# A change to a kernel

A Trainium2 kernel in raw Bass. Each change is traced through the code before it is run; then its result is given, and at the end why.

## The inputs

From the reference program:

~~~python
D_MODEL = 1024
BATCH = 1
SEQ = 512
DEPTH = 4
DEC_BATCH = 8
DEC_SEQ = 1
PAST_LEN = 4096
PAGE_SIZE = 128
N_MIXERS = 3
N_SCONV_LAYERS = (DEPTH + 2) // 3
N_RWKV_LAYERS = (DEPTH + 1) // 3
N_GLA_LAYERS = DEPTH // 3
CONV_W = 3
RMS_EPS = 1e-6
N_MOD = 6
RWKV_HEAD = 64
RWKV_HEADS = D_MODEL // RWKV_HEAD
RWKV_DECAY_LORA = 64
RWKV_A_LORA = 64
RWKV_GATE_LORA = 128
RWKV_GN_EPS = 64e-5
GLA_HEADS = 4
GLA_DK_TOTAL = D_MODEL // 2
GLA_DV_TOTAL = D_MODEL
GLA_DK = GLA_DK_TOTAL // GLA_HEADS
GLA_DV = GLA_DV_TOTAL // GLA_HEADS
GLA_GATE_RANK = 16
GLA_GATE_NORMALIZER = 16.0
GLA_CHUNK = 64
D_FF = ((8 * D_MODEL // 3 + 127) // 128) * 128
kernel_name = 'hybrid_sconv_rwkv7_gla_convffn_adaln_step'
~~~

The reference program's inputs, by name, type and shape:

~~~text
x_prompt: float32 [1, 512, 1024]
x_sample: float32 [8, 1, 1024]
state_conv_a: float32 [2, 8, 2, 1024]
state_shift_b: float32 [1, 8, 1024]
state_wkv_b: float32 [1, 8, 16, 64, 64]
state_gla_c: float32 [1, 8, 4, 128, 256]
state_conv_ffn: float32 [4, 8, 2, 2816]
c_prompt: float32 [1, 1024]
c_sample: float32 [8, 1024]
ada_w: float32 [4, 1024, 6144]
ada_b: float32 [4, 6144]
norm_g: float32 [4, 4, 1024]
sconv_w_in: float32 [2, 1024, 3072]
sconv_conv_w: float32 [2, 3, 1024]
sconv_w_out: float32 [2, 1024, 1024]
rwkv_mu: float32 [1, 6, 1024]
rwkv_w_rkv: float32 [1, 3, 1024, 1024]
rwkv_w0: float32 [1, 1024]
rwkv_w1: float32 [1, 1024, 64]
rwkv_w2: float32 [1, 64, 1024]
rwkv_a0: float32 [1, 1024]
rwkv_a1: float32 [1, 1024, 64]
rwkv_a2: float32 [1, 64, 1024]
rwkv_g1: float32 [1, 1024, 128]
rwkv_g2: float32 [1, 128, 1024]
rwkv_k_k: float32 [1, 1024]
rwkv_k_a: float32 [1, 1024]
rwkv_r_k: float32 [1, 16, 64]
rwkv_lnx_w: float32 [1, 1024]
rwkv_lnx_b: float32 [1, 1024]
rwkv_w_o: float32 [1, 1024, 1024]
gla_w_in: float32 [1, 1024, 3072]
gla_wa1: float32 [1, 1024, 16]
gla_wa2: float32 [1, 16, 512]
gla_ba: float32 [1, 512]
gla_onorm_g: float32 [1, 256]
gla_w_o: float32 [1, 1024, 1024]
ffn_w_up: float32 [4, 1024, 5632]
ffn_conv_w: float32 [4, 3, 2816]
ffn_conv_b: float32 [4, 2816]
ffn_w_down: float32 [4, 2816, 1024]
~~~

## The kernel

This version passes the check below. Parts that the changes do not touch are left out, as marked.

~~~python
import math
from contextlib import ExitStack
import concourse.bass as bass
from concourse import mybir
F32 = mybir.dt.float32
F32R = mybir.dt.float32r
ALU = mybir.AluOpType
ACT = mybir.ActivationFunctionType
AX = mybir.AxisListType
P = 128
D = 1024
TP = 512
NS = 8
T = TP + NS
HALF = T // 2
KT = D // P
DFF = 2816
FT = DFF // P
NSEQ = 1 + NS
MODT = 6 * KT
GT = 3 * KT
# ... lines 22 to 24 left out
HD = 64
NCH = TP // HD
# ... lines 27 to 29 left out
GH = 4
# ... lines 31 to 35 left out
NG = 4
TG = T // NG
SPAN = 3 * TG
# ... lines 39 to 43 left out
QUAD = 32
# ... lines 45 to 48 left out
def trunk_kernel(nc, A, O, depth):
    ctx = ExitStack()
    with ctx:
        cursor = [(nc.sbuf_base + 63) // 64 * 64]
        def at(name, shape, dt, offset):
            return nc.alloc_sbuf_tensor_at(name, shape, dt, offset=offset)
# ... lines 55 to 63 left out
        u_hi = sb("u_hi", [P, KT, T], F32R)
        u_lo = sb("u_lo", [P, KT, T], F32R)
        proj = at("proj", [P, KT, T], F32, u_off)
        big_off = cursor[0]
        hid_hi = sb("hid_hi", [P, FT, T], F32R)
        hid_lo = sb("hid_lo", [P, FT, T], F32R)
        w_raw_at = cursor[0]
        w_raw = sb("w_raw", [P, 2, KT, P])
# ... lines 72 to 75 left out
        vecs = sb("vecs", [P, 7 * P])
# ... lines 77 to 80 left out
        ident = sb("ident", [P, P])
        ones = sb("ones", [P, QUAD])
        eps_col = sb("eps_col", [P, 1])
        std_at = cursor[0]
        std = sb("std", [P, T])
        rstd = sb("rstd", [P, T])
# ... lines 87 to 94 left out
        s8 = sb("s8", [P, 1, KT, NS])
        pair_ones = sb("pair_ones", [P, P])
# ... lines 97 to 100 left out
        eps_gn = sb("eps_gn", [P, 1])
        sum_cols = sb("sum_cols", [P, 3 * QUAD - 1])
        tile_cols, head_cols = sum_cols[:, 0:2 * QUAD - 1], sum_cols[:, QUAD + 1:3 * QUAD - 1]
        warm = sb("warm", [P, 1])
# ... lines 105 to 107 left out
        end_decay = sb("end_decay", [P, 2, 4])
        assert cursor[0] <= nc.sbuf_usable_end, cursor[0]
        slab_bytes = KT * T * 4
# ... lines 111 to 114 left out
        rw_u, rw_r, rw_k = slab("rw_u", 2), slab("rw_r", 3), slab("rw_k", 4)
        rw_y, proj_b = rw_kk, rw_G
        gate_off = gate_at
        rw_v = at("rw_v", [P, KT, T], F32, gate_off)
        rw_d = at("rw_d", [P, KT, T], F32, gate_off)
# ... lines 120 to 126 stand in the diff
            return xf[:, m % 2, :] if m >= 5 * KT or m % 4 < 2 else xf2[:, m % 2, :]
# ... lines 128 to 139 stand in the diff
        for q in range(2):
            o = u_off + q * 8224
# ... lines 142 to 155 left out
        wkv_out = at("wkv_out", [P, KT, HD], F32, w_hi_at)
# ... lines 157 to 190 left out
        bank = [ctx.enter_context(nc.psum_tensor(f"bank{i}", [P, 512], F32)) for i in range(8)]
        tile_ps = [(bank[0], bank[1]), (bank[2], bank[3])]
        ss_ps = (bank[4], bank[5])
# ... lines 194 to 196 left out
        def sem(name):
            return ctx.enter_context(nc.semaphore(name))
# ... lines 199 to 204 left out
        w_loaded = [sem(f"w_loaded{i}") for i in range(2)]
# ... lines 206 to 208 left out
        tile_free = [sem(f"tile_free{i}") for i in range(2)]
# ... lines 210 to 242 left out
        dve_step = sem("dve_step")
# ... lines 244 to 270 left out
        srow_turned, srow_copied = sem("srow_turned"), sem("srow_copied")
        sstate_loaded, s_y_done, s_state_out = sem("sstate_loaded"), sem("s_y_done"), sem("s_state_out")
        scores_masked = sem("scores_masked")
        exp_done, bd_ready, keys_built = sem("exp_done"), sem("bd_ready"), sem("keys_built")
        sc_done, tok_done, tok_ready = sem("sc_done"), sem("tok_done"), sem("tok_ready")
        ct_ready, t1_mm, t1_ready, d_mm, mmt_ready = (sem("ct_ready"), sem("t1_mm"), sem("t1_ready"), sem("d_mm"),
                                                      sem("mmt_ready"))
# ... lines 278 to 286 stand in the diff
        pieces = []
        nrow = 0
# ... lines 289 to 314 left out
        def vec(name, i):
            c = col[name] + i
            return vecs[:, ds(c, 1)]
# ... lines 318 to 362 left out
        @block.sync
# ... lines 364 to 374 stand in the diff
                sp.dma_start(ada_raw[:, s, :], src.rearrange("p a c -> p (a c)")).then_inc(ada_loaded[s], 16)
            def load_ada_pair(a, l, c0, pair):
                for s in range(2):
                    load_ada(a + 2 * pair + s, s, l, (2 * pair + s) % KT, c0 + (2 * pair + s) // KT * ADA_W)
            def load_state(q, src):
                sp.wait_ge(st_turned, q + 1)
                sp.dma_start(st_in[0:2 * NS, q_par, :], src).then_inc(st_loaded[q_par], 16)
            w = A["ada_w"][0].rearrange("(k p) c -> p k c", p=P)
            for i in range(GT // PRO_T):
                if i == len(ada_pro):
                    sp.wait_ge(pro_mod_mm, 1)
                sp.dma_start(ada_pro[i % len(ada_pro)][:, :, :], w[:, :, i * PRO_T * P:(i + 1) * PRO_T * P])\
                  .then_inc(ada_pro_loaded[i], 16)
            sp.wait_ge(st_zeroed, 1)
            for p in plan:
# ... lines 390 to 404 left out
                elif p["kind"] == "rproj":
                    for k, src in enumerate((A["rwkv_w1"][j], A["rwkv_a1"][j], A["rwkv_g1"][j][:, 0:HD],
                                             A["rwkv_g1"][j][:, HD:2 * HD])):
# ... lines 408 to 414 stand in the diff
                            for e in range(2):
                                load_block(n0 + 4 + KT * i + 2 * it + e, e, w[:, :, ds((2 * it + e) * P, P)])
                            for e in range(2):
                                load_ada(a0 + KT * i + 2 * it + e, e, l, 2 * it + e, GT * P + i * ADA_W)
                    sp.wait_ge(block_done, n0 + 28 + 2)
                    sp.dma_start(lora2[:, 0, :], A["rwkv_w2"][j]).then_inc(lora_loaded, 16)
                    sp.dma_start(lora2[:, 1, :], A["rwkv_a2"][j]).then_inc(lora_loaded, 16)
                elif p["kind"] == "gproj":
# ... lines 423 to 425 left out
                    with sp.Fori(0, ADA_G) as g:
                        for i in range(KT // 2):
                            for e in range(2):
                                load_block(n0 + 2 + KT * g + 2 * i + e, e, w[:, :, ds((KT * g + 2 * i + e) * P, P)])
                            load_ada_pair(a0 + KT * g, l, GT * P + g * ADA_W, i)
                    sp.dma_start(wa2[:, :, :], A["gla_wa2"][0].rearrange("(i r) c -> r i c", i=2)).then_inc(wa2_loaded, 16)
                    st = A["state_gla_c"][0].rearrange("b h k v -> k (b h) v")
# ... lines 433 to 441 stand in the diff
                        for e in range(2):
                            load_block(n0 + 2 * it + e, e, w[:, :, ds((2 * it + e) * P, P)])
# ... lines 444 to 482 left out
        def _(pool):
# ... lines 484 to 542 left out
            for p in plan:
# ... lines 544 to 613 left out
                elif p["kind"] == "rwkv":
                    def masked(w, q, g, lvl):
                        if lvl:
                            pool.wait_ge(t1_mm, 10 * w + 2 * lvl + g - 1)
                        else:
                            pool.wait_ge(mmt_ready, 12 * w + g + 1)
# ... lines 620 to 627 left out
                    with pool.Fori(0, NCH) as c:
                        for q in range(2):
# ... lines 630 to 644 stand in the diff
                        for e in range(2):
# ... lines 646 to 667 left out
        def _(act):
# ... lines 669 to 731 left out
            for p in plan:
# ... lines 733 to 783 left out
                elif p["kind"] == "rproj":
                    act.wait_ge(shift_turned, 2)
                    act.activation(shift_rows[:, 0:512], bank[6][0:NSEQ, :], ACT.Copy)
                    act.activation(shift_rows[:, 512:D], bank[7][0:NSEQ, :], ACT.Copy).then_inc(urows_copied, 1)
                    act.wait_ge(urows_copied, 1)
                    act.dma_start(O["shift_b_prompt"][0], shift_rows[0:1, :]).then_inc(shift_out, 16)
                    act.dma_start(O["shift_b_sample"][0], shift_rows[1:NSEQ, :]).then_inc(shift_out, 16)
                    def mix_high(o):
# ... lines 792 to 797 left out
                            act.wait_ge(block_done, n0 + 4 + KT * (o - 4) + 2)
# ... lines 799 to 808 stand in the diff
                    lora_tile(n0, 0, t_lora[:, 0, :], ACT.Tanh)
                    mix_high(2)
                    half_of = lambda _n: n0 // 2 + 1
                    high(n0 + 2, 0)
# ... lines 813 to 822 stand in the diff
                            mix_high(4 + i)
# ... lines 824 to 826 left out
                        def proj_tile(it, e, ahead):
# ... lines 828 to 832 left out
                            dst = dst_slab[:, ds(2 * it + e, 1), :].rearrange("p a t -> p (a t)")
                            evacuate(None, e, n, dst).then_inc(tile_free[e], 1)
# ... lines 835 to 941 left out
                elif p["kind"] == "rwkv":
# ... lines 943 to 979 left out
                    for k in range(KT):
                        if k >= 2:
                            act.wait_ge(keys_ready, k - 1)
                        act.activation(tmp8[:, 4 + k % 2, :], rw_b[:, k, :], ACT.Identity,
                                       bias=one_less_ka[:, k:k + 1], scale=vec("rwkv_k_a", k)).then_inc(knorm_done, 1)
                    sample_rows_out(2)
                    def exponents(c, q):
                        src, b = rw_G[:, 4 * q:4 * q + 4, ds(HD * c, HD)], bd[q]
# ... lines 988 to 999 left out
                    def tokens_out(w):
                        for i, (n, bk) in enumerate(((2, 4), (0, 1), (1, 3))):
                            act.wait_ge(tok_done, 3 * w + i + 1)
                            act.activation(tok[:, :, n * HD:(n + 1) * HD],
                                           bank[bk][:, 0:4 * HD].rearrange("p (i t) -> p i t", i=4), ACT.Copy).then_inc(tok_ready, 1)
                    def scan_step(c, q, one_more, two_more):
                        w = 2 * c + q
                        for lvl in range(len(LEVELS)):
                            for g in range(2):
                                act.wait_ge(t1_mm, 10 * w + 2 * lvl + g + 1)
                                act.activation(t1[:, 2 * g:2 * g + 2, :],
                                               bank[2 * g][:, 0:2 * HD].rearrange("p (i t) -> p i t", i=2),
                                               ACT.Copy).then_inc(t1_ready, 1)
                            if lvl == 0:
                                act.wait_ge(rhs_mm, w + 1)
# ... lines 1015 to 1022 stand in the diff
                        act.wait_ge(y_mm, w + 1)
                        act.activation(rw_y[:, 4 * q:4 * q + 4, ds(HD * c, HD)],
                                       bank[6][:, 0:4 * HD].rearrange("p (i t) -> p i t", i=4), ACT.Copy)\
                           .then_inc(y_ready, 1)
# ... lines 1027 to 1032 left out
                    with act.Fori(0, NCH - 1) as c:
                        for q in range(2):
# ... lines 1035 to 1073 stand in the diff
                elif p["kind"] == "out":
                    act.activation(warm[:, :], eps_col[:, :], ACT.Sqrt)
                    def out_pair(it, final):
                        for e in range(2):
# ... lines 1078 to 1083 left out
                            dst = p["proj"][:, ds(2 * it + e, 1), :].rearrange("p a t -> p (a t)")
                            evacuate(None, e, n, dst).then_inc(tile_free[e], 1)
# ... lines 1086 to 1145 left out
        def _(pe):
# ... lines 1147 to 1185 left out
            def gemm(n, s, slot, xh, xl, k0, nk, start, stop, ready=None, width=P, mix=0):
                pe.wait_ge(hi_done, n + 1)
                for k in range(nk):
                    if ready is x_ready:
                        pe.wait_ge(x_ready[k % 2], (mix * KT + k) // 2 + 1)
                    elif ready is not None:
                        pe.wait_ge(ready[0], ready[1] + k + 1)
                    for i, x in enumerate((xh, xl)):
                        for half in range(2):
                            pe.matmul(tile_ps[slot][half][0:width, 0:HALF], w_hi[:, s, k, 0:width],
                                      x[:, k0 + k, half * HALF:(half + 1) * HALF],
                                      start=start and k == 0 and i == 0, stop=False)
                pe.wait_ge(lo_done, n + 3)
                for k in range(nk):
                    for half in range(2):
                        mm = pe.matmul(tile_ps[slot][half][0:width, 0:HALF], w_lo[:, s, k, 0:width],
                                       xh[:, k0 + k, half * HALF:(half + 1) * HALF], start=False, stop=stop and k == nk - 1)
                return mm.then_inc(block_done, 1)
# ... lines 1204 to 1240 left out
            def head_sums(out, k, squares):
                c0 = QUAD - 2 - 2 * k
                return group_sums(out, head_cols[:, c0:c0 + QUAD], squares, k == 0, k == KT - 1)
            def spread_rows(slot, c0, n):
                for g in range(NG):
                    out = tile_ps[slot][0][:, g * TG:(g + 1) * TG] if g < NG - 1 else tile_ps[slot][1][:, 0:TG]
                    m = P // n
                    for i in range(n):
                        c = g * QUAD + c0 + i
                        mm = pe.matmul(out[i * m:(i + 1) * m, :], ident[:, c:c + 1].to_broadcast([P, m]), rstd[:, 0:TG],
                                       start=True, stop=True)
                return mm
# ... lines 1253 to 1288 left out
            for p in plan:
# ... lines 1290 to 1323 left out
                elif p["kind"] == "rproj":
# ... lines 1325 to 1332 left out
                    for k in range(KT):
                        mm = pe.transpose(bank[6 + k // 4][0:NSEQ, (k % 4) * P:(k % 4 + 1) * P],
                                          rw_u[:, k, TP - 1:T], ident[:, :])
                    mm.then_inc(shift_turned, 1)
                    for o, (k, x) in enumerate(((0, (u_hi, u_lo)), (1, (xb_hi, xb_lo)), (2, (u_hi, u_lo)))):
# ... lines 1338 to 1344 stand in the diff
                        nb, tb = n0 + 4 + KT * i, t0 + 4 + KT * i
                        for it in range(KT // 2):
                            for e in range(2):
                                pe.wait_ge(tile_free[e], tb // 2 + it + 1)
# ... lines 1349 to 1352 left out
                elif p["kind"] == "gproj":
                    pe.wait_ge(mod_ready, ada_group(p))
                    for k in range(2):
                        pe.wait_ge(tile_free[k], t0 // 2 + 1)
# ... lines 1357 to 1469 left out
                elif p["kind"] == "rwkv":
# ... lines 1471 to 1502 left out
                    def both(out, left, right, start=True, stop=True):
                        for rs in heads:
                            mm = pe.matmul(out(rs), left(rs), right(rs), start=start, stop=stop)
                        return mm
# ... lines 1507 to 1526 left out
                    def scan_step(c, q):
# ... lines 1528 to 1592 left out
                        pe.wait_ge(st_updated, w + 2)
# ... lines 1594 to 1606 left out
                        turn_sample(j)
# ... lines 1608 to 1659 stand in the diff
                        for e in range(2):
                            pe.wait_ge(tile_free[e], t0 // 2 + it + 1)
                            gemm(n0 + 2 * it + e, e, e, xh, xl, 0, KT, True, True, (ready, r0) if e == 0 else None)
                elif p["kind"] == "up":
                    pe.wait_ge(std_done, p["norm"])
                    def hidden_tile(it, e, first=False):
                        q = q0 + 2 * it + e
                        turn_state(q, q0 // 2 + it, e)
                        if first:
                            pe.wait_ge(tile_free[0], t0 // 2 + 1)
                            pe.wait_ge(tile_free[1], t0 // 2 + 1)
# ... lines 1671 to 1708 left out
        def _(dve):
            step = [0]
            base = [0]
            def link(ins):
                step[0] += 1
                ins.then_inc(dve_step, 1)
                dve.wait_ge(dve_step, base[0] + step[0])
# ... lines 1716 to 1789 left out
            def spread_parts(slot):
                return ((slice(0, SPAN), tile_ps[slot][0][:, 0:SPAN]), (slice(SPAN, T), tile_ps[slot][1][:, 0:TG]))
# ... lines 1792 to 1794 left out
            for p in plan:
# ... lines 1796 to 1950 left out
                    def sample(b):
                        dve.wait_ge(gvb_mm, b + 1)
                        dve.wait_ge(gs_decayed, b + 1)
                        for hd in range(GH):
                            x = b * GH + hd
                            vb = bank[4 + hd // 2][:, (hd % 2) * GDV:(hd % 2 + 1) * GDV]
                            ins = dve.scalar_tensor_tensor(g_sS[:, x, :], vb, g_k[:, hd, TP + b:TP + b + 1],
                                                           g_sS[:, x, :], ALU.mult, ALU.add)
                        ins.then_inc(gs_ready, 1)
                        dve.wait_ge(gs_ready, b + 1)
                        dve.sem_inc(gvb_used, 1)
# ... lines 1962 to 1995 left out
                elif p["kind"] == "rwkv":
# ... lines 1997 to 2028 left out
                    def sample_state(c, j):
                        vs, W = ds(KT * c, KT), s_tmp[:, :, :]
                        S = s_state[:, vs, :]
                        dve.wait_ge(dve_step, base[0] + step[0])
                        if j == 0:
                            ins = dve.tensor_tensor(W, S, rows_of(3), ALU.mult)
                        elif j == 1:
                            ins = dve.tensor_reduce(s_vec[:, 6, vs], W, AX.X, ALU.add)
                        elif j == 2:
                            ins = dve.tensor_tensor(S, S, rows_of(5), ALU.mult)
                        elif j == 3:
                            ins = dve.tensor_tensor(W, cols_of(6, vs), rows_of(4), ALU.mult)
                        elif j in (4, 6):
                            ins = dve.tensor_tensor(S, S, W, ALU.add)
                        elif j == 5:
                            ins = dve.tensor_tensor(W, cols_of(2, vs), rows_of(1), ALU.mult)
                        elif j == 7:
                            ins = dve.tensor_tensor(W, S, rows_of(0), ALU.mult)
                        else:
                            ins = dve.tensor_reduce(s_vec[:, 7, vs], W, AX.X, ALU.add)
                        step[0] += 1
                        ins.then_inc(dve_step, 1)
# ... lines 2051 to 2053 left out
                    dve.sem_inc(st_updated, 2)
# ... lines 2055 to 2060 left out
                           .then_inc(keys_built, 1)
# ... lines 2062 to 2070 stand in the diff
                           .then_inc(scores_masked, 1)
                    def first_inverse(w, q):
                        lm = low_mask[:, :].unsqueeze(1).to_broadcast([P, 2, HD])
# ... lines 2074 to 2076 left out
                        for g in range(2):
# ... lines 2078 to 2081 left out
                            dve.tensor_tensor(mv, mv, idb, ALU.add).then_inc(mmt_ready, 1)
                    def scan_step(c, q, one_more, two_more):
                        w = 2 * c + q
                        for lvl in range(len(LEVELS)):
                            for g in range(2):
                                gs = slice(2 * g, 2 * g + 2)
                                dve.wait_ge(d_mm, 10 * w + 2 * lvl + g + 1)
                                dve.wait_ge(mmt_ready, 12 * w + 2 * lvl + g + 1)
                                dv = bank[2 * g + 1][:, 0:4 * HD].rearrange("p (i t) -> p i t", i=2)
                                lo = 0 if lvl < len(LEVELS) - 1 else HD
                                dve.tensor_tensor(mmt[:, gs, lo:2 * HD], mmt[:, gs, lo:2 * HD], dv[:, :, lo:2 * HD],
# ... lines 2093 to 2114 stand in the diff
                                                           end_decay[:, q, i:i + 1], st_end[:, i, :],
                                                           ALU.mult, ALU.add)
# ... lines 2117 to 2133 stand in the diff
                            scan_step(c, q, True, True)
                        assert step[0] == PER, step[0]
                    after_loop(b0, s0, PER, NCH - 1)
                    for q in range(2):
# ... lines 2138 to 2184 stand in the diff
                    with dve.Fori(0, p["iters"]) as it:
                        loop_steps(PER, it)
# ... lines 2187 to 2196 left out
                elif p["kind"] in ("out", "down"):
                    per = 1 if p["kind"] == "out" else 3
                    b, s, PER = base[0], step[0], 2
# ... lines 2200 to 2236 left out
    arrays, ins, outs = {}, {}, {}
# ... lines 2238 to 2240 left out
        ins[name] = nc.dram_tensor(f"in_{name}_dram", a.shape, F32, kind="ExternalInput").ap()
# ... lines 2242 to 2246 left out
~~~

## The check

Each version is built for the chip and then run in the instruction-level simulator with its race detector on. The run must end, and the outputs must be finite and agree with the reference within bounds. A version can fail by a data race, a semaphore race, a deadlock, NaN or inf, wrong values, a read of memory that it has not written, or a refusal by the build. The simulator fills memory that was never written with NaN and refuses most reads of bytes that still belong to an earlier tile.

## Change 1, to the kernel above

~~~diff
--- before.py
+++ after.py
@@ -120,7 +120,7 @@
         half_off = big_off + 5 * slab_bytes
         t_lora = at("t_lora", [HD, 2, T], F32, half_off)
         rw_ST = at("rw_ST", [P, KT, HD], F32, half_off)
-        t_g = at("t_g", [HD, 2, T], F32, half_off + 2 * T * 4)
+        t_g = at("t_g", [P, T], F32, half_off + 2 * T * 4)
         xf = at("xf", [P, 2, T], F32, std_at)
         xf2 = at("xf2", [P, 2, T], F32, big_off + 4 * slab_bytes)
         def mix_tile(m):
@@ -128,12 +128,13 @@
         lora2 = at("lora2", [HD, 2, D], F32, u_off + slab_bytes)
         gn_tmp = slab("gn_tmp", 0)
         gated_sb = at("gated_sb", [P, 2, T], F32, big_off + 4 * T * 4)
-        g2 = at("g2", [HD, 2, D], F32, big_off + 2 * slab_bytes)
+        g2 = at("g2", [P, D], F32, big_off + 2 * slab_bytes)
         tmp8 = at("tmp8", [P, KT, T], F32, u_off)
         s_state = at("s_state", [P, HD, HD], F32, u_off + slab_bytes)
         pad = [at(f"pad{i}", [P, KT * (P + 2)], F32, w_raw_at + 19456 + i * 4608) for i in range(2)]
         s_vec = at("s_vec", [P, 8, HD], F32, w_raw_at + 28672)
         s_tmp = at("s_tmp", [P, KT, HD], F32, w_raw_at + 30720)
+        bonus_ones = at("bonus_ones", [P, KT, P], F32, w_raw_at + 19456)
         SAMPLE_ROWS = ((0, rw_r), (2, rw_v), (5, rw_G), (3, rw_kk), (4, rw_b), (1, rw_k))
         PAD_BANKS = (7, 7, 7, 6, 6, 6)
         bd = []
@@ -278,9 +279,9 @@
         rhs_mm, rhs_ready, u_mm, uu_ready = sem("rhs_mm"), sem("rhs_ready"), sem("u_mm"), sem("uu_ready")
         y_mm, y_ready, st_mm, st_updated = sem("y_mm"), sem("y_ready"), sem("st_mm"), sem("st_updated")
         wkv_copied, wkv_out_done = sem("wkv_copied"), sem("wkv_out_done")
-        g2_loaded, mean_mm, centred, csq_done, var_mm, gstd_done, ynorm_done, r_scaled = (
+        g2_loaded, mean_mm, centred, csq_done, var_mm, gstd_done, ynorm_done, bonus_ready = (
             sem("g2_loaded"), sem("mean_mm"), sem("centred"), sem("csq_done"), sem("var_mm"), sem("gstd_done"),
-            sem("ynorm_done"), sem("r_scaled"))
+            sem("ynorm_done"), sem("bonus_ready"))
         rk_ready, bonus_mm, g_mm, gated, yhi_done, xy_ready = (sem("rk_ready"), sem("bonus_mm"), sem("g_mm"),
                                                                sem("gated"), sem("yhi_done"), sem("xy_ready"))
         col = {}
@@ -364,11 +365,11 @@
         def _(sp):
             for t in range(4):
                 sp.dma_start(x_rows[:, t, :], A["x_prompt"][0, t * P:(t + 1) * P, :]).then_inc(rows_loaded, 16)
-            def load_block(n, s, src):
+            def load_block(n, s, src, c0=0):
                 sp.wait_ge(lo_done, n + 1)
                 nk = src.shape[1]
                 m = src.shape[2]
-                sp.dma_start(w_raw[:, s, 0:nk, 0:m], src).then_inc(w_loaded[s], 16)
+                sp.dma_start(w_raw[:, s, 0:nk, c0:c0 + m], src).then_inc(w_loaded[s], 16)
             def load_ada(a, s, l, k, c0):
                 sp.wait_ge(ada_used, a + 1)
                 src = A["ada_w"][l].rearrange("(k p) c -> p k c", p=P)[:, ds(k, 1), ds(c0, ADA_W)]
@@ -408,7 +409,7 @@
                         if k == 2:
                             sp.wait_ge(block_done, n0 + 2)
                             sp.dma_start(shift_in[:, :], A["state_shift_b"][j]).then_inc(shift_loaded, 16)
-                        load_block(n0 + k, k % 2, src.rearrange("(k p) c -> p k c", p=P))
+                        load_block(n0 + k, k % 2, src.rearrange("(k p) c -> p k c", p=P), HD if k == 3 else 0)
                     for i in range(3):
                         w = A["rwkv_w_rkv"][j, i].rearrange("(k p) c -> p k c", p=P)
                         with sp.Fori(0, KT // 2) as it:
@@ -433,9 +434,15 @@
                     for half in range(2):
                         hs = slice(half * NS * GH // 2, (half + 1) * NS * GH // 2)
                         sp.dma_start(g_sS[:, hs, :], st[:, hs, :]).then_inc(gS_loaded, 16)
+                elif p["kind"] == "rwkv":
+                    sp.wait_ge(s_y_done, 1)
+                    sp.dma_start(O["wkv_b_sample"][0].rearrange("b h v k -> (b h) v k"), s_state[:, :, :])\
+                      .then_inc(s_state_out, 16)
+                    sp.wait_ge(wkv_copied, 1)
+                    for hh in range(2):
+                        sp.dma_start(O["wkv_b_prompt"][0, 0].rearrange("(j a) v k -> a v j k", a=2)[hh],
+                                     wkv_out[hh * HD:(hh + 1) * HD, :, :]).then_inc(wkv_out_done, 16)
                 elif p["kind"] == "out":
-                    if l % 3 == 1:
-                        sp.wait_ge(srow_turned, 8)
                     w = {0: A["sconv_w_out"][j], 1: A["rwkv_w_o"][j % 1], 2: A["gla_w_o"][j % 1]}[l % 3]
                     w = w.rearrange("(k p) c -> p k c", p=P)
                     with sp.Fori(0, p["iters"]) as it:
@@ -630,15 +637,15 @@
                             for lvl in range(len(LEVELS)):
                                 for g in range(2):
                                     masked(2 * c + q, q, g, lvl)
-                    for k in range(KT):
-                        pool.wait_ge(r_scaled, k + 1)
+                    pool.wait_ge(bd_ready, 2 * NCH)
+                    for k in range(KT):
                         pool.tensor_tensor(rw_r[:, k, :], rw_r[:, k, :], rw_k[:, k, :], ALU.mult).then_inc(rk_ready, 1)
                     pool.wait_ge(s_state_out, 16)
                     for k in range(KT):
                         if k == 7:
                             low(n0, n0 % 2)
                         pool.wait_ge(yhi_done, k + 1)
-                        pool.tensor_tensor(u_lo[:, k, :], gated_sb[:, k % 2, :], u_hi[:, k, :].bitcast(F32),
+                        pool.tensor_tensor(u_lo[:, k, 0:TP], gated_sb[:, k % 2, 0:TP], u_hi[:, k, 0:TP].bitcast(F32),
                                            ALU.subtract).then_inc(xy_ready, 1)
                 elif p["kind"] == "out":
                     with pool.Fori(0, p["iters"]) as it:
@@ -799,10 +806,10 @@
                         for k in range(KT):
                             act.wait_ge(mixed, KT * o + k + 1)
                             act.activation(hi[:, k, :], mix_tile(KT * o + k), ACT.Copy).then_inc(xhi_done, 1)
-                    def lora_tile(n, s, dst, func):
+                    def lora_tile(n, s, dst, func, rs=slice(0, HD)):
                         act.wait_ge(block_done, n + 3)
-                        act.activation(dst[:, 0:HALF], tile_ps[s][0][0:HD, 0:HALF], func)
-                        act.activation(dst[:, HALF:T], tile_ps[s][1][0:HD, 0:HALF], func).then_inc(tile_free[s], 1)
+                        act.activation(dst[:, 0:HALF], tile_ps[s][0][rs, 0:HALF], func)
+                        act.activation(dst[:, HALF:T], tile_ps[s][1][rs, 0:HALF], func).then_inc(tile_free[s], 1)
                     half_of = lambda _n: n0 // 2
                     mix_high(0)
                     mix_high(1)
@@ -813,10 +820,10 @@
                     lora_tile(n0 + 1, 1, t_lora[:, 1, :], ACT.Copy)
                     mix_high(3)
                     high(n0 + 3, 1)
-                    lora_tile(n0 + 2, 0, t_g[:, 0, :], ACT.Sigmoid)
+                    lora_tile(n0 + 2, 0, t_g[0:HD, :], ACT.Sigmoid)
                     half_of = lambda _n: n0 // 2 + 2
                     high(n0 + 4, 0)
-                    lora_tile(n0 + 3, 1, t_g[:, 1, :], ACT.Sigmoid)
+                    lora_tile(n0 + 3, 1, t_g[HD:P, :], ACT.Sigmoid, slice(HD, P))
                     act.wait_ge(shift_out, 32)
                     for i, dst_slab in enumerate((rw_r, rw_k, rw_v)):
                         if i < 2:
@@ -1015,8 +1022,13 @@
                                 act.activation(rhs_sb[:, :, :], bank[4][:, 0:4 * HD].rearrange("p (i t) -> p i t", i=4),
                                                ACT.Copy).then_inc(rhs_ready, 1)
                             if lvl == 1 and two_more:
-                                act.wait_ge(bd_ready, w + 1)
                                 exponents(c + 1, q)
+                            if not one_more and lvl < 4:
+                                for k in range(2 * lvl, 2 * lvl + 2):
+                                    ins = act.activation(bonus_ones[:, k, :], pair_ones[:, :], ACT.Copy,
+                                                         scale=vec("rwkv_r_k", k))
+                                if lvl == 3:
+                                    ins.then_inc(bonus_ready, 1)
                         act.wait_ge(u_mm, w + 1)
                         act.activation(uu[:, :, :], bank[5][:, 0:4 * HD].rearrange("p (i t) -> p i t", i=4), ACT.Copy)\
                            .then_inc(uu_ready, 1)
@@ -1035,39 +1047,29 @@
                             scan_step(c, q, True, True)
                     for q in range(2):
                         scan_step(NCH - 1, q, q == 0, False)
-                    act.dma_start(g2[:, :, :], A["rwkv_g2"][0].rearrange("(i r) c -> r i c", i=2)).then_inc(g2_loaded, 16)
-                    act.wait_ge(s_y_done, 1)
-                    act.dma_start(O["wkv_b_sample"][0].rearrange("b h v k -> (b h) v k"), s_state[:, :, :])\
-                       .then_inc(s_state_out, 16)
+                    act.dma_start(g2[:, :], A["rwkv_g2"][0]).then_inc(g2_loaded, 16)
+                    act.activation(warm[:, :], eps_col[:, :], ACT.Sqrt)
                     act.wait_ge(srow_turned, 7)
                     for hh in range(2):
                         rs = slice(hh * HD, (hh + 1) * HD)
                         ins = act.activation(rw_y[rs, :, TP:T],
-                                             bank[1][rs, 0:P].rearrange("p (b k a) -> p a k b", b=NS, a=2)[:, hh, :, :],
+                                             bank[6][rs, 0:P].rearrange("p (b k a) -> p a k b", b=NS, a=2)[:, hh, :, :],
                                              ACT.Copy)
                     ins.then_inc(srow_copied, 1)
                     act.wait_ge(srow_turned, 8)
-                    act.activation(wkv_out[:, :, :], bank[0][:, :].rearrange("p (i t) -> p i t", i=KT), ACT.Copy)\
+                    act.activation(wkv_out[:, :, :], bank[7][:, :].rearrange("p (i t) -> p i t", i=KT), ACT.Copy)\
                        .then_inc(wkv_copied, 1)
-                    act.wait_ge(wkv_copied, 1)
-                    for hh in range(2):
-                        rs = slice(hh * HD, (hh + 1) * HD)
-                        act.dma_start(O["wkv_b_prompt"][0, 0].rearrange("(j a) v k -> a v j k", a=2)[hh],
-                                      wkv_out[rs, :, :]).then_inc(wkv_out_done, 16)
-                    act.wait_ge(st_updated, 2 * NCH + 2)
-                    for k in range(KT):
-                        act.activation(rw_r[:, k, :], rw_r[:, k, :], ACT.Copy, scale=vec("rwkv_r_k", k))\
-                           .then_inc(r_scaled, 1)
-                        act.wait_ge(centred, k + 1)
+                    for k in range(KT):
+                        act.wait_ge(centred, max(k + 2, 3))
                         if k >= 2:
                             act.wait_ge(var_mm, k - 1)
                         act.activation(gn_tmp[:, k % 2, :], rw_y[:, k, :], ACT.Square).then_inc(csq_done, 1)
                     act.wait_ge(var_mm, KT)
-                    act.activation(std[:, 0:TG], bank[6][:, 0:TG], ACT.Sqrt, bias=eps_gn[:, 0:1], scale=1.0 / HD)\
+                    act.activation(std[:, 0:TG], bank[4][:, 0:TG], ACT.Sqrt, bias=eps_gn[:, 0:1], scale=1.0 / HD)\
                        .then_inc(gstd_done, 1)
                     for k in range(KT):
                         act.wait_ge(gated, k + 1)
-                        act.activation(u_hi[:, k, :], gated_sb[:, k % 2, :], ACT.Copy).then_inc(yhi_done, 1)
+                        act.activation(u_hi[:, k, 0:TP], gated_sb[:, k % 2, 0:TP], ACT.Copy).then_inc(yhi_done, 1)
                     act.wait_ge(wkv_out_done, 32)
                     half_of = lambda _n: n0 // 2
                     high(n0, n0 % 2)
@@ -1338,7 +1340,7 @@
                         pe.wait_ge(tile_free[k % 2], t0 // 2 + k // 2 + 1)
                         gemm(n0 + k, k % 2, k % 2, *x, 0, KT, True, True, x_ready, width=HD, mix=o)
                     pe.wait_ge(tile_free[1], t0 // 2 + 2)
-                    gemm(n0 + 3, 1, 1, u_hi, u_lo, 0, KT, True, True, width=HD)
+                    gemm(n0 + 3, 1, 1, u_hi, u_lo, 0, KT, True, True)
                     pe.wait_ge(urows_copied, 1)
                     for i in range(3):
                         x = (xb_hi, xb_lo) if i % 2 == 0 else (u_hi, u_lo)
@@ -1608,52 +1610,84 @@
                     for c in range(NCH):
                         for q in range(2):
                             scan_step(c, q)
+                    sample = lambda x: x[:, :, TP:T]
+                    def mean_of(k):
+                        if k >= 2:
+                            pe.wait_ge(centred, k - 1 + (k >= 4))
+                        pe.matmul(bank[k % 2][:, :], pair_ones[:, :], rw_y[:, k, 0:TP], start=True, stop=True)\
+                          .then_inc(mean_mm, 1)
+                    def bonus_of(k):
+                        pe.wait_ge(rk_ready, k + 1)
+                        if k >= 2:
+                            pe.wait_ge(ynorm_done, k - 1)
+                        pe.matmul(bank[2 + k % 2][:, :], bonus_ones[:, k, :], rw_r[:, k, 0:TP], start=True, stop=True)\
+                          .then_inc(bonus_mm, 1)
+                    def squares_of(k):
+                        pe.wait_ge(csq_done, k + 1)
+                        head_sums(bank[4], k, gn_tmp[:, k % 2, :]).then_inc(var_mm, 1)
+                    pe.wait_ge(mmt_ready, 24 * NCH)
+                    pe.wait_ge(y_ready, 2 * NCH + 1)
+                    pe.wait_ge(bonus_ready, 1)
+                    mean_of(0)
+                    mean_of(1)
                     pe.wait_ge(s_y_done, 1)
-                    pe.wait_ge(mmt_ready, 24 * NCH)
                     for rs in heads:
-                        mm = pe.matmul(bank[1][rs, 0:P], s_vec[:, 7, :], ident[:, :], start=True, stop=True)
+                        mm = pe.matmul(bank[6][rs, 0:P], s_vec[:, 7, :], ident[:, :], start=True, stop=True)
                     mm.then_inc(srow_turned, 1)
                     pe.wait_ge(st_updated, 2 * NCH + 2)
                     for k in range(KT):
-                        mm = both(lambda rs: bank[0][rs, k * HD:(k + 1) * HD], lambda rs: rw_ST[rs, k, :],
+                        mm = both(lambda rs: bank[7][rs, k * HD:(k + 1) * HD], lambda rs: rw_ST[rs, k, :],
                                   lambda rs: ident[rs, rs])
                     mm.then_inc(srow_turned, 1)
+                    bonus_of(0)
+                    pe.wait_ge(srow_copied, 7)
+                    pe.matmul(bank[5][:, 0:KT * NS], pair_ones[:, :], sample(rw_y), start=True, stop=True).then_inc(mean_mm, 1)
+                    bonus_of(1)
+                    for k in range(2, KT + 2):
+                        if k < KT:
+                            mean_of(k)
+                        squares_of(k - 2)
+                        if k < KT:
+                            bonus_of(k)
+                    for k in range(KT):
+                        mm = pe.matmul(bank[5][:, (KT + k) * NS:(KT + k + 1) * NS], bonus_ones[:, k, :], rw_r[:, k, TP:T],
+                                       start=True, stop=True)
+                    mm.then_inc(bonus_mm, 1)
+                    def spread_sample():
+                        for j in range(KT):
+                            for i in range(2):
+                                c = (NG - 1) * QUAD + 2 * j + i
+                                mm = pe.matmul(bank[4][i * HD:(i + 1) * HD, 256 + j * NS:256 + (j + 1) * NS],
+                                               ident[:, c:c + 1].to_broadcast([P, HD]), rstd[:, TP - SPAN:TG],
+                                               start=True, stop=True)
+                        mm.then_inc(var_mm, 1)
+                    def spread_tile(k):
+                        if k >= 2:
+                            pe.wait_ge(ynorm_done, max(KT, KT + k - 2))
+                        for g in range(NG):
+                            n = min(TG, TP - g * TG)
+                            for i in range(2):
+                                c = g * QUAD + 2 * k + i
+                                mm = pe.matmul(bank[k % 4][i * HD:(i + 1) * HD, g * TG:g * TG + n],
+                                               ident[:, c:c + 1].to_broadcast([P, HD]), rstd[:, 0:n],
+                                               start=True, stop=True)
+                        mm.then_inc(var_mm, 1)
+                    pe.wait_ge(centred, KT + 2)
+                    spread_tile(0)
+                    spread_tile(1)
+                    spread_sample()
+                    pe.wait_ge(g2_loaded, 16)
+                    for k in range(KT):
+                        c0 = (3 * KT + k) * NS
+                        pe.matmul(bank[5][:, c0:c0 + NS], g2[:, k * P:(k + 1) * P], t_g[:, TP:T], start=True, stop=True)
                     pe.wait_ge(wkv_copied, 1)
-                    pe.wait_ge(srow_copied, 7)
-                    pe.wait_ge(y_ready, 2 * NCH + 1)
-                    pe.wait_ge(g2_loaded, 16)
-                    for k in range(KT + 1):
-                        if k < KT:
-                            if k:
-                                pe.wait_ge(centred, k)
-                            for half in range(2):
-                                mm = pe.matmul(tile_ps[0][half][:, 0:HALF], pair_ones[:, :],
-                                               rw_y[:, k, half * HALF:(half + 1) * HALF], start=True, stop=True)
-                            mm.then_inc(mean_mm, 1)
-                            pe.wait_ge(rk_ready, k + 1)
-                            if k:
-                                pe.wait_ge(ynorm_done, k)
-                            for half in range(2):
-                                mm = pe.matmul(ss_ps[half][:, 0:HALF], pair_ones[:, :],
-                                               rw_r[:, k, half * HALF:(half + 1) * HALF], start=True, stop=True)
-                            mm.then_inc(bonus_mm, 1)
-                        if k:
-                            pe.wait_ge(csq_done, k)
-                            head_sums(bank[6], k - 1, gn_tmp[:, (k - 1) % 2, :]).then_inc(var_mm, 1)
-                    pe.wait_ge(centred, KT + 1)
-                    pe.wait_ge(ynorm_done, KT)
-                    for k in range(KT):
-                        if k >= 2:
-                            pe.wait_ge(ynorm_done, KT + k - 1)
-                        spread_rows(k % 2, 2 * k, 2).then_inc(var_mm, 1)
+                    for k in range(KT):
                         if k >= 2:
                             pe.wait_ge(gated, k - 1)
-                        for half in range(2):
-                            for i in range(2):
-                                mm = pe.matmul(bank[4 + 2 * (k % 2) + half][:, 0:HALF], g2[:, i, k * P:(k + 1) * P],
-                                               t_g[:, i, half * HALF:(half + 1) * HALF], start=(i == 0),
-                                               stop=(i == 1))
-                        mm.then_inc(g_mm, 1)
+                        pe.matmul(bank[6 + k % 2][:, :], g2[:, k * P:(k + 1) * P], t_g[:, 0:TP], start=True, stop=True)\
+                          .then_inc(g_mm, 1)
+                        if k + 2 < KT:
+                            spread_tile(k + 2)
                 elif p["kind"] == "out":
                     xh, xl, ready, r0 = p["x"]
                     with pe.Fori(0, p["iters"]) as it:
@@ -2062,9 +2096,9 @@
                     def receptances(c, q):
                         b = bd[q]
                         dve.tensor_tensor(b["ZR"][:, :, HD:2 * HD], rw_r[:, 4 * q:4 * q + 4, ds(HD * c, HD)],
-                                          b["Ep"][:, :, 1:HD + 1], ALU.mult)
-                        dve.tensor_copy(end_decay[:, q, :], b["Ep"][:, :, HD:HD + 1].rearrange("p i a -> p (i a)"))\
-                           .then_inc(bd_ready, 1)
+                                          b["Ep"][:, :, 1:HD + 1], ALU.mult).then_inc(bd_ready, 1)
+                    def end_decays(q):
+                        return dve.tensor_copy(end_decay[:, q, :], bd[q]["Ep"][:, :, HD:HD + 1].rearrange("p i a -> p (i a)"))
                     def mask_scores(w, q, i):
                         dve.wait_ge(sc_done, 4 * w + i + 1)
                         dve.tensor_tensor(sc[q][:, i, :], bank[4 + (i + 1) % 4][:, 0:SCW], sc_mask[:, :], ALU.mult)\
@@ -2093,22 +2127,21 @@
                                                   ALU.add).then_inc(mmt_ready, 1)
                             if one_more and lvl < 4:
                                 mask_scores(w + 1, 1 - q, lvl)
-                            if lvl in (0, 4):
-                                sample_state(c, 4 * q + q + (0, 0, 0, 0, 1)[lvl])
                             if two_more and lvl == 1:
                                 dve.wait_ge(exp_done, w + 3)
                                 dve.wait_ge(tok_done, 3 * w + 3)
                                 build(c + 1, q)
-                        sample_state(c, 5 * q + 2)
+                        for j in range(2):
+                            sample_state(c, 5 * q + j)
                         if one_more:
                             dve.wait_ge(u_mm, w + 1)
                             first_inverse(w + 1, 1 - q)
-                        sample_state(c, 5 * q + 3)
                         dve.wait_ge(st_updated, w + 1)
                         link(dve.tensor_tensor(st_end[:, :, :], rw_ST[:, 4 * q:4 * q + 4, :],
                                                end_decay[:, q, :].unsqueeze(2).to_broadcast([P, 4, HD]), ALU.mult))
-                        if q == 0:
-                            sample_state(c, 4)
+                        if two_more:
+                            dve.wait_ge(y_mm, w + 1)
+                            receptances(c + 1, q)
                         dve.wait_ge(st_mm, w + 1)
                         for i in range(4):
                             ins = dve.scalar_tensor_tensor(rw_ST[:, 4 * q + i, :], bank[7][:, i * HD:(i + 1) * HD],
@@ -2117,17 +2150,20 @@
                         ins.then_inc(st_updated, 1)
                         if two_more:
                             dve.wait_ge(st_updated, w + 3)
-                            receptances(c + 1, q)
+                            link(end_decays(q))
+                        for j in range(2, 4 + (q == 0)):
+                            sample_state(c, 5 * q + j)
                     for q in range(2):
                         dve.wait_ge(exp_done, q + 1)
                         build(0, q)
                         receptances(0, q)
+                        link(end_decays(q))
                     for i in range(4):
                         mask_scores(0, 0, i)
                     first_inverse(0, 0)
                     dve.wait_ge(srow_copied, 6)
                     dve.wait_ge(sstate_loaded, 16)
-                    b0, s0, PER = base[0], step[0], 2 * 3 + 9
+                    b0, s0, PER = base[0], step[0], 2 * 4 + 9
                     with dve.Fori(0, NCH - 1) as c:
                         loop_steps(PER, c)
                         for q in range(2):
@@ -2138,47 +2174,67 @@
                         scan_step(NCH - 1, q, q == 0, False)
                     dve.wait_ge(dve_step, base[0] + step[0])
                     dve.sem_inc(s_y_done, 1)
-                    for k in range(KT + 1):
-                        if k < KT:
-                            dve.wait_ge(mean_mm, k + 1)
-                            for half in range(2):
-                                hs = slice(half * HALF, (half + 1) * HALF)
-                                ins = dve.scalar_tensor_tensor(rw_y[:, k, hs], tile_ps[0][half][:, 0:HALF], -1.0 / HD,
-                                                               rw_y[:, k, hs], ALU.mult, ALU.add)
-                            ins.then_inc(centred, 1)
-                        if k:
-                            dve.wait_ge(bonus_mm, k)
-                            for half in range(2):
-                                hs = slice(half * HALF, (half + 1) * HALF)
-                                ins = dve.tensor_tensor(rw_v[:, k - 1, hs], rw_v[:, k - 1, hs], ss_ps[half][:, 0:HALF],
-                                                        ALU.mult)
-                            ins.then_inc(ynorm_done, 1)
+                    sample = lambda x: x[:, :, TP:T]
+                    columns = lambda b, c0: bank[b][:, c0:c0 + KT * NS].rearrange("p (k s) -> p k s", k=KT)
+                    per_tile = lambda name: vecs[:, col[name]:col[name] + KT].unsqueeze(2).to_broadcast([P, KT, NS])
+                    def centre(k):
+                        dve.wait_ge(mean_mm, k + 1 + (k >= 2))
+                        dve.scalar_tensor_tensor(rw_y[:, k, 0:TP], bank[k % 2][:, :], -1.0 / HD, rw_y[:, k, 0:TP],
+                                                 ALU.mult, ALU.add).then_inc(centred, 1)
+                    def value_bonus(k):
+                        dve.wait_ge(bonus_mm, k + 1)
+                        dve.tensor_tensor(rw_v[:, k, 0:TP], rw_v[:, k, 0:TP], bank[2 + k % 2][:, :],
+                                          ALU.mult).then_inc(ynorm_done, 1)
+                    centre(0)
+                    centre(1)
+                    dve.wait_ge(mean_mm, 3)
+                    dve.scalar_tensor_tensor(sample(rw_y), columns(5, 0), -1.0 / HD, sample(rw_y), ALU.mult, ALU.add)\
+                       .then_inc(centred, 1)
+                    value_bonus(0)
+                    for k in range(2, KT):
+                        centre(k)
+                        value_bonus(k - 1)
+                    value_bonus(KT - 1)
                     dve.wait_ge(gstd_done, 1)
                     dve.reciprocal(rstd[:, 0:TG], std[:, 0:TG]).then_inc(centred, 1)
-                    for k in range(KT + 2):
-                        if k < KT:
-                            dve.wait_ge(var_mm, KT + k + 1)
-                            for cols, r in spread_parts(k % 2):
-                                ins = dve.scalar_tensor_tensor(rw_y[:, k, cols], rw_y[:, k, cols],
-                                                               vec("rwkv_lnx_w", k), r, ALU.mult, ALU.mult)
-                            ins.then_inc(ynorm_done, 1)
-                        if 1 <= k <= KT:
-                            j = k - 1
-                            dve.wait_ge(ynorm_done, KT + j + 1)
-                            step[0] += 1
-                            dve.scalar_tensor_tensor(rw_y[:, j, :], rw_y[:, j, :], vec("rwkv_lnx_b", j), rw_v[:, j, :],
-                                                     ALU.add, ALU.add).then_inc(dve_step, 1)
+                    dve.wait_ge(bonus_mm, KT + 1)
+                    dve.tensor_tensor(sample(rw_v), sample(rw_v), columns(5, KT * NS), ALU.mult).then_inc(ynorm_done, 1)
+                    link(dve.tensor_tensor(sample(rw_y), sample(rw_y), per_tile("rwkv_lnx_w"), ALU.mult))
+                    def scaled(k):
+                        dve.wait_ge(var_mm, KT + k + 1 + (k >= 2))
+                        dve.scalar_tensor_tensor(rw_y[:, k, 0:TP], rw_y[:, k, 0:TP], vec("rwkv_lnx_w", k),
+                                                 bank[k % 4][:, :], ALU.mult, ALU.mult).then_inc(ynorm_done, 1)
+                    def shifted(k):
+                        dve.wait_ge(ynorm_done, KT + k + 2)
+                        step[0] += 1
+                        dve.scalar_tensor_tensor(rw_y[:, k, 0:TP], rw_y[:, k, 0:TP], vec("rwkv_lnx_b", k),
+                                                 rw_v[:, k, 0:TP], ALU.add, ALU.add).then_inc(dve_step, 1)
+                    def gate_tile(k, behind):
+                        dve.wait_ge(dve_step, base[0] + step[0] - behind)
+                        dve.wait_ge(g_mm, k + 1)
                         if k >= 2:
-                            j = k - 2
-                            dve.wait_ge(dve_step, base[0] + step[0] - (k <= KT))
-                            dve.wait_ge(g_mm, j + 1)
-                            if j >= 2:
-                                dve.wait_ge(xy_ready, j - 1)
-                            for half in range(2):
-                                hs = slice(half * HALF, (half + 1) * HALF)
-                                ins = dve.tensor_tensor(gated_sb[:, j % 2, hs], rw_y[:, j, hs],
-                                                        bank[4 + 2 * (j % 2) + half][:, 0:HALF], ALU.mult)
-                            ins.then_inc(gated, 1)
+                            dve.wait_ge(xy_ready, k - 1)
+                        dve.tensor_tensor(gated_sb[:, k % 2, 0:TP], rw_y[:, k, 0:TP], bank[6 + k % 2][:, :], ALU.mult)\
+                           .then_inc(gated, 1)
+                    scaled(0)
+                    scaled(1)
+                    shifted(0)
+                    dve.wait_ge(var_mm, KT + 3)
+                    link(dve.tensor_tensor(sample(rw_y), sample(rw_y), columns(4, 256), ALU.mult))
+                    link(dve.tensor_tensor(sample(rw_y), sample(rw_y), per_tile("rwkv_lnx_b"), ALU.add))
+                    link(dve.tensor_tensor(sample(rw_y), sample(rw_y), sample(rw_v), ALU.add))
+                    dve.wait_ge(g_mm, 1)
+                    link(dve.tensor_tensor(s8[:, 0], sample(rw_y), columns(5, 3 * KT * NS), ALU.mult))
+                    dve.wait_ge(s_state_out, 16)
+                    link(dve.tensor_copy(sample(u_hi), s8[:, 0]))
+                    dve.tensor_tensor(sample(u_lo), s8[:, 0], sample(u_hi).bitcast(F32), ALU.subtract)
+                    shifted(1)
+                    gate_tile(0, 1)
+                    for k in range(2, KT):
+                        scaled(k)
+                        shifted(k)
+                        gate_tile(k - 1, 1)
+                    gate_tile(KT - 1, 0)
                     link(dve.memset(gate[:, :, 0:2], 0.0))
                 elif p["kind"] == "up":
                     b, s, PER = base[0], step[0], 2 * 3
~~~

### Trace

1. The hunks, in order.
   - `t_g` becomes [P, T] and `g2` becomes [P, D]. `bonus_ones` [P, KT, P] appears at `w_raw_at + 19456`.
   - The `r_scaled` semaphore becomes `bonus_ready`.
   - `load_block` gains `c0`. Block n0+3 loads into columns 64:128, runs at full width, and its `lora_tile` reads rows 64:128.
   - SP takes over both wkv output DMAs and loses its own `srow_turned` wait.
   - Pool waits `bd_ready` 16 instead of `r_scaled`, and its `u_lo` work narrows to 0:TP.
   - ACT drops a `bd_ready` wait before `exponents`, builds `bonus_ones`, and reads banks 6, 7 and 4 in the tail.
   - The PE tail is rebuilt: means in banks 0/1, bonus in 2/3, squares in 4, sample columns in 5, gate in 6/7.
   - In the DVE scan, `end_decays` is split from `receptances`, `sample_state` calls move, and PER becomes 17. The DVE tail is rebuilt with sample columns handled apart.

2. Space. `t_g` spans half_off+4160 to +6240. The half slab is 91520−83200 = 8320 bytes, and `rw_ST` (2048 bytes) ends before `t_g`. `g2` shrinks to 4096 bytes. `bonus_ones` takes 4096 bytes, inside the 4160 bytes of `pad[0]` and below `s_vec` at +28672. Other tenants of rows 64:128 lie in left-out lines.

3. Gate LoRA. Is anything unwritten read by the full-width gemm? Slot 1 columns 0:64 of `w_raw` were loaded by block n0+1, and 64:128 by n0+3. `high(n0+3, 1)` carries no width; its body is left out. PSUM rows 64:128 go to `t_g[HD:P]`, with matching start partitions. Rows 0:63 are computed but not read. A K=128 product with `g2` then equals the old two-part sum.

4. ACT without the `bd_ready` wait. Could `exponents(c+1, q)` overwrite `Ep` before `end_decays` has read it? `end_decays` for step w is issued and linked in step w−2 (or the prologue). `first_inverse(w)` is issued later on DVE, in step w−1. Its `mmt_ready` gates PE, whose `t1_mm` ACT awaits at level 1. That chain orders the read first.

5. Early `receptances(c+1, q)`. It overwrites the R half of `ZR` after `dve.wait_ge(y_mm, w + 1)`. Scores for w came before that, and `st_mm` is left to tokens and `uu` as far as printed lines show. The only PE wait on DVE state printed in the scan step, `st_updated, w + 2`, is met by step w−1, so no printed cycle forms. `end_decay[:, q]` is overwritten after `st_updated, w + 3`, hence after its last reader.

6. Step count. One link per q is new, so 2·3+9 becomes 2·4+9 = 17. Sample steps are q=0: 0 to 4 and q=1: 5 to 8, nine in order, each waiting on `dve_step`.

7. `bonus_ones`. Levels 0 to 3 of the last step write k = 0 to 7, then `bonus_ready` is 1. Pads were consumed before `srow_copied` 6, which DVE awaits before the loop. Pool's `low(n0)` may rewrite that area only after `yhi_done` 7, behind `gated` 7 and `g_mm` 7. Matmuls complete in program order, so the `bonus_ones` reads are finished.

8. Pool's in-place `rw_r`. `bd_ready` gets 2 + 14 = 16 increments, so every receptance read of `rw_r` is complete. Scaling by r_k has moved into the stationary matrix, which gives the same sum over p.

9. Mean counts. `centred`: centre(0)=1, centre(1)=2, sample=3, centre(2)=4, centre(7)=9, reciprocal=10. `mean_of(2)` waits 1, `mean_of(4)` waits 4, `mean_of(7)` waits 7: each is the reader two tiles back. `mean_mm`: 1, 2, sample 3, tile 2 is 4; `centre(2)` waits 4. ACT squares wait 3, 3, 4, up to 9, so sample columns are centred too. PE awaits `centred` KT+2 = 10.

10. Bonus counts. `bonus_of(2)` waits `ynorm_done` 1, `bonus_of(7)` waits 6. DVE's `value_bonus(1)` needs `bonus_mm` 2, issued before `mean_of(2)`. No cycle appears on the first, middle or last trip.

11. Normalisation. `var_mm`: squares 8, spreads 9 and 10, sample 11, spread(2) 12. `scaled(2)` waits 12. `ynorm_done`: 8, sample 9, scaled(0) 10. `spread_tile(4)` reuses bank 0 and waits 10; `spread_tile(7)` reuses bank 3 and waits 13, scaled(3). Group 3 has 512−390 = 122 prompt columns, and the sample slice is 122:130, as needed.

12. Gate. `gate_tile(0, 1)` trails `shifted(1)` by one, so `shifted(0)` is done. The last call uses 0. PE reuses bank 6 for k=2 after `gated` 1, which DVE reaches without needing g(2). Bank 6 was emptied before `srow_copied` 7, bank 7 before `wkv_copied`.

13. Bank 5. DVE signals `centred` 10 on the reciprocal, then reads `columns(5, KT * NS)`, columns 64:128, and signals `ynorm_done` 9. PE after `centred` 10 runs spreads 0, 1 and the sample, none waiting on `ynorm_done`, then writes bank 5 columns 192:256. No printed wait orders that write after the DVE read. The bytes differ, but the Trainium skill's PSUM page says different engines collide by bank and quadrant even on disjoint columns. In time, PE first issues 8+8+16 = 32 matmuls, while DVE has one 64-element operation whose `bonus_mm` 9 was signalled long before. An actual overlap is remote; a bank-granular ordering check could object.

14. Output copies. SP's `wkv_copied` follows `srow_turned` 8, replacing the removed wait before `w_raw` loads. `s_state` lies in `u_lo`; both the Pool and DVE writers await `s_state_out` 16. ACT's `high` awaits `wkv_out_done` 32. The DVE sample writes of `u_hi` and `u_lo` precede `gated` 1, so `xy_ready` covers them for PE.

15. Operands. Each new DVE operation has at most one PSUM input, Pool touches no PSUM, and the outputs of 512 fp32 fill exactly one bank.

16. Weighing. Counts, aliases and arithmetic close. The riskiest access is the bank 5 write of step 13: disjoint bytes, behind 32 matmuls, but without a semaphore. A pass is expected, with a bank race as the main alternative.

Verdict before the run: it passes the check (chance of passing: 68 in 100).

### Result

The version failed with a data race.

~~~text
PsumBankConflict: PSUM bank conflict (core 0): PE WRITE(bank5) and the earlier DVE READ(bank5) both use PSUM bank 5, partitions 0-31, and nothing orders them: the earlier instruction is DVE instruction #1178 and engine PE is only synchronized with DVE instructions through #1177.
Prior Instruction I-26919 : DVE TensorTensor wait:S[bonus_mm]>=9 out=[dt.float32@rw_v_96_set+512:[[4160, 128], [520, 8], [1, 8]]] in=[dt.float32@rw_v_96_set+512:[[4160, 128], [520, 8], [1, 8]], dt.float32@bank5_set+64:[[512, 128], [1, 64]]] op=AluOpType.mult  update:S[ynorm_done]++1
Current Instruction I-16205 :  PE Matmult wait:S[g2_loaded]>=16 out=[dt.float32@bank5_set+192:[[512, 128], [1, 8]]] in=[dt.float32@t_g_100_set+512:[[520, 128], [1, 8]], dt.float32@g2_106_set:[[1024, 128], [1, 128]]] start_tensor_calc=True stop_tensor_calc=True tile_size=(128, 128) tile_position=(0, 0) 
~~~

## Trying a fix

Step 13 found this. The current PE write at `bank5_set+192` is the first gate sample matmul; the prior DVE read at `bank5_set+64`, instruction #1178, signals `ynorm_done` 9. PE is synchronized only through #1177, the reciprocal behind `centred` 10. A wait for `ynorm_done` 9 is missing.

~~~diff
--- before.py
+++ after.py
@@ -1678,4 +1678,5 @@
                     spread_sample()
                     pe.wait_ge(g2_loaded, 16)
+                    pe.wait_ge(ynorm_done, KT + 1)
                     for k in range(KT):
                         c0 = (3 * KT + k) * NS
~~~

Eight `value_bonus` calls and the sample product make `ynorm_done` 9, so `KT + 1` orders the bank 5 read before every gate sample matmul. DVE needs only `gstd_done` and `bonus_mm` 9 to get there, both owed to earlier PE work, so no cycle forms. Later increments come from DVE after the counted ones. The remaining risk is a fault later in the rebuilt tail, such as the sample writes or the hand-over to the output product, though their printed counts close. Chance of passing: 84 in 100.

The patched version passed the check.

The run confirms the added order between the bank 5 read and the gate sample matmuls, and with it the whole patched version; no hunk was tested alone, and it was not run on a chip. The patch cures the fault. It gives up only the freedom of PE to start the gate matmuls before DVE has finished the sample bonus product. The printed lines show another possible mend, not run: DVE could do the sample bonus product before the reciprocal, so that `centred` 10 would cover the read.

## Why change 1 failed

The rule is in the message and in the Trainium skill's page "PSUM — Partial Sum Buffer": two engines must be ordered per bank and quadrant, even on disjoint columns.

The kernel before the change ran `pe.wait_ge(ynorm_done, KT)` after the last bonus read and before gate matmuls reused banks 4 and 5. The old wait for `centred` KT + 1 covered those reads as well, since the reciprocal followed them on DVE. The new tail dropped the `ynorm_done` wait at that place and put a further read of bank 5 after the reciprocal. The old count `KT` would not cover that read, which signals `ynorm_done` KT + 1.

On a chip, simultaneous access would raise `PSUM_COLLISION` and can return wrong data. Yet 32 matmuls, at about 25 ns or more each, stand against one 64-element DVE operation, so overlap looks unlikely. Harm is unclear; not run.

The trace in hindsight. Step 13 found the exact pair and the missing wait, then let it go: "An actual overlap is remote; a bank-granular ordering check could object." Step 16 then forecast a pass. It weighed durations, while the stated check has a race detector, and a data race is a question of what orders two accesses, not of how long they take. Thirty-two matmuls on PE give no ordering against DVE.

Step 13 also said that `bonus_mm` 9 was signalled "long before"; the code shows only that its matmuls precede the spreads on PE. It did not ask what the removed `pe.wait_ge(ynorm_done, KT)` had protected, or which count the new read after the reciprocal would need. The counts in steps 9 to 12 recount correctly, and the patched version, which changes none of them, passed.

To carry over. When a rewritten PSUM schedule puts several uses in one bank, match each access with the earlier accesses, reads and writes alike, that another engine makes to the same bank and quadrant, and find a wait or a chain of waits that orders the two. Disjoint columns and intervening work on the later engine's queue do not replace that order.
